# A change to a kernel

A Trainium2 kernel in Tile. Each change is traced through the code before it is run; then its result is given, and at the end why.

## The inputs

From the reference program:

~~~python
D_MODEL = 1024
BATCH = 1
SEQ = 256
DEPTH = 2
N_A_LAYERS = (DEPTH + 1) // 2
N_B_LAYERS = DEPTH - N_A_LAYERS
HEAD_DIM = 64
N_HEADS = D_MODEL // HEAD_DIM
N_KV = 4
GQA_R = N_HEADS // N_KV
KV_DIM = N_KV * HEAD_DIM
NUM_BUCKETS = 32
MAX_DISTANCE = 2048
CMP_BLOCK = 32
CMP_STRIDE = 16
CMP_HIDDEN = 256
SEL_BLOCK = 64
SEL_TOPN = 8
SEL_Q_CHUNK = 16
FORCE_BONUS = 100.0
WIN = 256
BAND_BLOCK = 128
DILATIONS = ((128, 1), (512, 4), (2048, 16))
N_DIL = len(DILATIONS)
FFN_HIDDEN = -(-8 * D_MODEL // (3 * 256)) * 256
RMS_EPS = 1e-6
NEG_INF = -1e30
A_IN_DIM = D_MODEL + 6 * KV_DIM + 3 * N_HEADS
B_Q_DIM = N_DIL * D_MODEL
SHARED_KV_DIM = N_DIL * 2 * KV_DIM
DEPTH_2 = 1
CHUNK = 64
Q_BLOCK = 128
A_HEADS = 8
A_HEAD_DIM = 64
A_WIDTH = A_HEADS * A_HEAD_DIM
IDX_HEADS = 4
IDX_DIM = 64
TOPK_MAX = 256
REL_BUCKETS = 32
REL_MAX_DIST = 128
SSM_GROUPS = 16
SSM_GROUP_CH = 16
SSM_WIDTH = SSM_GROUPS * SSM_GROUP_CH
SSM_STATE = 64
DT_MIN = 0.001
DT_MAX = 0.1
MEM_TOKENS = 256
def setup_inputs(seed=0):
    out = dict(first_inputs(seed))
    for name, value in second_inputs(seed + 1).items():
        if name != "x":
            out[name + "_2"] = value
    return out
def setup_inputs(seed=0):
    import zlib
    import numpy as np
    out = dict(_drawn_inputs(seed))
    spreads = {}
    factors = {'a_b_gate': 2.858,
     'a_pe_k': 4.849,
     'kv_norm': 2.996,
     'ffn1_norm_2': 4.311,
     'mix_norm_2': 3.569,
     'a_q_gain_2': 8.0,
     'a_k_gain_2': 8.0,
     'ssm_lambda_re_2': 64.0,
     'ssm_lambda_im_2': 27.008,
     'ssm_log_dt_2': 29.76,
     'ssm_b_re_2': 38.496,
     'ssm_b_im_2': 37.824,
     'ssm_c_re_2': 39.936,
     'ssm_c_im_2': 36.856,
     'mem_norm_2': 8.0,
     'm_q_gain_2': 8.0,
     'm_k_gain_2': 8.0,
     'ffn2_norm_2': 7.12,
     'final_norm_2': 7.801,
     'rel_bias_2': 3.456}
    for name, (base, spread) in spreads.items():
        noise = np.random.default_rng([zlib.crc32(name.encode()), seed]).standard_normal(out[name].shape)
        drawn = base * np.exp(spread * noise) if base else spread * noise
        out[name] = __import__('jax').numpy.asarray(drawn.astype(out[name].dtype))
    for name, factor in factors.items():
        out[name] = (out[name] * factor).astype(out[name].dtype)
    return out
~~~

## The kernel

This version passes the check below. Parts that the changes do not touch are left out, as marked.

~~~python
import itertools
import math
from contextlib import ExitStack
import numpy as np
import concourse.bass as bass
import concourse.tile as tile
from concourse import mybir
from concourse.bass import ds, ts
F32 = mybir.dt.float32
F32R = mybir.dt.float32r
AF = mybir.ActivationFunctionType
ALU = mybir.AluOpType
AX = mybir.AxisListType
PSUM = bass.MemoryType.PSUM
P = 128
S = 256
D = 1024
KD = D // P
FF = 2816
KF = FF // P
EPS = 1e-6
BIG = 1e30
AHEAD = 400
BEHIND = 100
WARM = 12
NU = 384
GAINS = [
# ... lines 28 to 45 left out
VOFF, NVEC = _layout()
COFF = {}
# ... lines 48 to 51 left out
NCON = _n
def _bucket_causal(d):
    if d < 16:
        return d
    k = 0
    while k < 15 and d ** 16 >= 16 ** 16 * 2 ** (7 * (k + 1)):
        k += 1
    return 16 + k
def _bucket_both(r):
    n = abs(r)
    if n < 8:
        b = n
    else:
        k = 0
        while k < 7 and n * n >= 64 * 2 ** (k + 1):
            k += 1
        b = 8 + k
    return b + (16 if r > 0 else 0)
def _shape_consts():
# ... lines 71 to 77 left out
        for qb in range(2):
# ... lines 79 to 93 left out
    return con, oh.reshape(32, 2 * NU), um.reshape(16, 4 * NU)
def blocks(t):
    return t.rearrange("p (b q) -> p b q", b=2)
def flipped(t):
    return blocks(t)[:, :, ::-1]
class Builder:
    def __init__(self, ctx, tc, A):
        self.ctx, self.tc, self.nc, self.A = ctx, tc, tc.nc, A
        nc = self.nc
        e = ctx.enter_context
        self.cpool = e(tc.tile_pool(name="const", bufs=1))
        self.xpool = e(tc.tile_pool(name="xres", bufs=1))
        self.pad(e(tc.tile_pool(name="pad0", bufs=1)), 192)
        self.xs_pool = e(tc.tile_pool(name="xsplit", bufs=2))
        self.pad(e(tc.tile_pool(name="pad1", bufs=1)), 320)
        self.raw = e(tc.tile_pool(name="raw", bufs=4))
        self.wsp = e(tc.tile_pool(name="wsplit", bufs=4))
        self.tmp = e(tc.tile_pool(name="tmp", bufs=2))
        self.mm = e(tc.tile_pool(name="mm", bufs=2, space=PSUM))
        self.sc = e(tc.tile_pool(name="sc", bufs=2, space=PSUM))
        self.tr = e(tc.tile_pool(name="tr", bufs=2, space=PSUM))
        self.ov = e(tc.tile_pool(name="ov", bufs=2, space=PSUM))
        self.uid = 0
        self.turn = 0
        self.wide = True
        self.vec = self.cpool.tile([P, NVEC], F32, name="vec")
        self.gains = self.cpool.tile([P, KD * len(GAINS)], F32, name="gains")
        nc.scalar.dma_start(self.gains, A["vec"][:, :KD * len(GAINS)])
        self.con = self.cpool.tile([P, NCON], F32, name="con")
        self.ident = self.con[:, COFF["ident"]:COFF["ident"] + P]
        self.ones = self.cpool.tile([P, P], F32, name="ones")
        nc.vector.memset(self.ones, 1.0)
        self.mhalf = self.cpool.tile([P, 16], F32, name="mhalf")
        nc.gpsimd.memset(self.mhalf, -0.5)
        for _ in range(WARM):
            nc.tensor.matmul(self.bank("mm")[:, :P], self.ones, self.ones, start=True, stop=True)
    def rest(self):
        self.nc.sync.dma_start(self.con, self.A["con"])
        self.nc.sync.dma_start(self.vec, self.A["vec"])
    def pad(self, pool, nbytes):
        self.nc.gpsimd.memset(pool.tile([P, nbytes // 4], F32, name="pad"), 0.0)
    def n(self, s):
        self.uid += 1
        return f"{s}_{self.uid}"
    def v(self, name, w):
        o = VOFF[name]
        return self.vec[:, o:o + w]
    def load(self, w, r0, kb, c0, cols, dst=None):
        nc = self.nc
        t = self.raw.tile([P, 8 * 256], F32, tag="raw", name=self.n("raw"))
        v = t[:, :kb * cols].rearrange("p (k c) -> p k c", c=cols)
        nc.sync.dma_start(v, w[r0:r0 + kb * P, c0:c0 + cols].rearrange("(k p) c -> p k c", p=P))
        return v
    def split(self, v, kb, cols):
        nc = self.nc
        h = self.wsp.tile([P, 1024], F32R, tag="wh", name=self.n("wh"))
        l = self.wsp.tile([P, 1024], F32R, tag="wl", name=self.n("wl"))
        hv = h[:, :kb * cols].rearrange("p (k c) -> p k c", c=cols)
        lv = l[:, :kb * cols].rearrange("p (k c) -> p k c", c=cols)
        nc.scalar.activation(hv, v, AF.Copy)
        nc.vector.tensor_tensor(lv, v, hv.bitcast(F32), ALU.subtract)
        return [(hv[:, k], lv[:, k]) for k in range(kb)]
    def units(self, w, K, c0, cols=256, step=8):
        kbs = [min(8, K // P - k) for k in range(0, K // P, 8)]
        raws, r0 = [], 0
        for kb in kbs:
            raws.append((self.load(w, r0, kb, c0, cols), kb))
            r0 += kb * P
        g = P
        while 2 * g <= cols and 2 * g * kbs[0] <= 1024:
            g *= 2
        for c in range(0, cols, g):
            hl = [u for v, kb in raws for k in range(0, kb, step) for u in self.split(v[:, k:min(k + step, kb), c:c + g], min(step, kb - k), g)]
            for i in range(0, g, P):
                yield [(h[:, i:i + P], l[:, i:i + P]) for h, l in hl]
    def ahead(self, units):
        first = next(units)
        return itertools.chain([first], units)
    def wide_units(self, w, K, c0, cols):
        res = []
        n = 1024 // cols
        for k0 in range(0, K // P, 2 * n):
            kb = min(2 * n, K // P - k0)
            v = self.load(w, k0 * P, kb, c0, cols)
            for k in range(0, kb, n):
                m = min(n, kb - k)
                res += self.split(v[:, k:k + m, :], m, cols)
        return res
    def mm3(self, ps, pairs):
        nc = self.nc
        n = len(pairs)
        for i, ((sh, sl), (mh, ml)) in enumerate(pairs):
            nc.tensor.matmul(ps, sh, mh, start=(i == 0), stop=False)
            nc.tensor.matmul(ps, sh, ml, start=False, stop=False)
            nc.tensor.matmul(ps, sl, mh, start=False, stop=(i == n - 1))
    def bank(self, tag):
        return getattr(self, tag).tile([P, 512], F32, tag=tag, name=self.n(tag))
    def take(self):
        tag = "mm"
        if self.wide:
            tag = ("mm", "sc", "tr", "mm", "sc", "tr", "ov")[self.turn % 7]
            self.turn += 1
        return self.bank(tag)
    def proj(self, unit, X):
        o = self.take()[:, :S]
        self.mm3(o, list(zip(unit, X)))
        return o
    def proj_tok(self, wide, X, tb, cols):
        o = self.take()[:, :cols]
        sl = slice(tb * P, tb * P + P)
        self.mm3(o, [((xh[:, sl], xl[:, sl]), w) for (xh, xl), w in zip(X, wide)])
        return o
    def split_act(self, src, name, k, pool=None, flip=False):
        nc = self.nc
        src = flipped(src) if flip else blocks(src)
        pool, pre = (pool, name) if pool else (self.xs_pool, "x")
        h = pool.tile([P, S], F32R, tag=f"{pre}h{k}", name=self.n(name + "h"))
        l = pool.tile([P, S], F32R, tag=f"{pre}l{k}", name=self.n(name + "l"))
        h3, l3 = blocks(h), blocks(l)
        nc.scalar.activation(h3, src, AF.Copy)
        nc.vector.tensor_tensor(l3, src, h3.bitcast(F32), ALU.subtract)
        return h, l
    def gain(self, name, k):
        return self.gains[:, VOFF[name] + k:VOFF[name] + k + 1]
    def gsplit(self, x, g, k):
        nc = self.nc
        h = self.xs_pool.tile([P, S], F32R, tag=f"xh{k}", name=self.n("xh"))
        l = self.xs_pool.tile([P, S], F32R, tag=f"xl{k}", name=self.n("xl"))
        nc.scalar.activation(h, x, AF.Copy, scale=g)
        nc.vector.scalar_tensor_tensor(l, x, g, h.bitcast(F32), ALU.mult, ALU.subtract)
        return h, l
    def sq_begin(self):
        return self.tmp.tile([P, 2, S], F32, tag="sqacc", name=self.n("sqacc"), bufs=1)
    def sq_add(self, acc, x, k, scale=1.0):
        nc = self.nc
        if k == 0:
            nc.scalar.activation(acc[:, 0], x, AF.Square, scale=scale)
        elif k == KD - 1:
            nc.scalar.activation(acc[:, 1], x, AF.Square, scale=scale)
        else:
            s = self.tmp.tile([P, S], F32, tag="sq", name=self.n("sq"), bufs=3)
            nc.scalar.activation(s, x, AF.Square, scale=scale)
            nc.gpsimd.tensor_tensor(acc[:, 0], acc[:, 0], s, ALU.add)
    def sq_sum(self, ps, acc):
        for tb in range(2):
            for i in range(2):
                self.nc.tensor.matmul(ps[:, tb:tb + 1], acc[:, i, tb * P:tb * P + P], self.ones[:, 0:1], start=(i == 0), stop=(i == 1))
    def rms(self, ss):
        nc = self.nc
        v = self.tmp.tile([P, 2], F32, tag="rv", name=self.n("rv"))
        nc.vector.tensor_scalar(v, ss, 1.0 / D, EPS, ALU.mult, ALU.add)
        r = self.tmp.tile([P, 2], F32, tag="rr", name=self.n("rr"), bufs=4)
        nc.gpsimd.tensor_tensor(r, v, self.mhalf[:, 0:2], ALU.pow)
        return r
    def rows(self, r):
        ps = self.bank("ov")[:, :S]
        for tb in range(2):
            self.nc.tensor.matmul(ps[:, tb * P:tb * P + P], r[:, tb:tb + 1].to_broadcast([P, P]), self.ident, start=True, stop=True)
        return ps
    def rows_kept(self, r):
        R = self.tmp.tile([P, S], F32, tag="R", name=self.n("R"))
        self.nc.vector.tensor_copy(R, self.rows(r))
        return R
    def rstd(self, acc):
        ps = self.bank("ov")
        self.sq_sum(ps, acc)
        r = self.rms(ps[:, 0:2])
        return self.rows_kept(r), r
    def norm_all(self, xs, gains):
        acc = self.sq_begin()
        X = [[] for _ in gains]
        with self.tc.high_priority(offset=AHEAD):
            for k in range(KD):
                for i, g in enumerate(gains):
                    X[i].append(self.gsplit(xs[k], self.gain(g, k), k))
            for k in range(KD):
                self.sq_add(acc, xs[k], k)
            R, r = self.rstd(acc)
        return X, R, r
    def norm_twice(self, pool, xs, first, second):
        nc = self.nc
        gg = pool.tile([P, KD], F32, name="gg")
        o1, o2 = VOFF[first], VOFF[second]
        nc.vector.tensor_tensor(gg, self.gains[:, o1:o1 + KD], self.gains[:, o2:o2 + KD], ALU.mult)
        acc, acc2 = self.sq_begin(), pool.tile([P, 2, S], F32, name="sqacc2")
        X = []
        with self.tc.high_priority(offset=AHEAD):
# ... lines 281 to 287 left out
            ss2 = pool.tile([P, 2], F32, name="ss2")
# ... lines 289 to 294 left out
            R = self.rows_kept(r2)
        self.scale(xs, first, self.rows(r1))
        return X, R
    def ffn(self, xs, gain, w_up, w_down, factor, between=None, after=None, skew=0):
        nc, tc = self.nc, self.tc
        with tc.tile_pool(name=self.n("hid"), bufs=1) as hp:
            if skew:
                self.pad(hp, skew)
            if after:
                X, R = self.norm_twice(hp, xs, after, gain)
            else:
                (X,), R, _ = self.norm_all(xs, [gain])
            H = []
            for mp in range(KF // 2):
# ... lines 309 to 312 left out
                for c in range(2):
# ... lines 314 to 316 left out
                    a = hp.tile([P, S], F32, tag="fa", name=self.n("fa"), bufs=2)
                    nc.vector.tensor_tensor(a, pa, R, ALU.mult)
                    b = hp.tile([P, S], F32, tag="fb", name=self.n("fb"), bufs=2)
# ... lines 320 to 322 left out
                    h = hp.tile([P, S], F32R, name=self.n("hh"), tag=f"hh{k}")
                    l = hp.tile([P, S], F32R, name=self.n("hl"), tag=f"hl{k}")
# ... lines 325 to 328 left out
    def out_proj(self, xs, w, K, X, factor):
        nc = self.nc
        for mp in range(4):
            for c, u in enumerate(self.units(w, K, mp * 256)):
                ps = self.proj(u, X)
                m = 2 * mp + c
                nc.vector.scalar_tensor_tensor(xs[m], ps, float(factor), xs[m], ALU.mult, ALU.add)
    def bias_rows(self):
        nc, A = self.nc, self.A
        self.u1 = nc.dram_tensor("u1_scratch", (4, 16, NU), F32, kind="Internal").ap()
        self.u2 = nc.dram_tensor("u2_scratch", (8, NU), F32, kind="Internal").ap()
        with self.tc.tile_pool(name="biasb", bufs=1) as bp:
            oh = bp.tile([32, 2 * NU], F32, name="oh")
            nc.sync.dma_start(oh, A["oh"])
            um = bp.tile([16, 4 * NU], F32, name="um")
            nc.sync.dma_start(um, A["um"])
            rbt = bp.tile([32, 24], F32, name="rbt")
# ... lines 346 to 349 left out
            u = bp.tile([16, 4, NU], F32, name="u1")
# ... lines 351 to 355 left out
            u2 = bp.tile([8, NU], F32, name="u2")
            nc.vector.tensor_scalar(u2, ps2[:8, :NU], -1.0, None, ALU.mult)
            nc.scalar.dma_start(self.u2, u2)
    def bias_tile(self, pool, u, row0, heads, tag, bufs):
        t = pool.tile([P, heads, S], F32, tag=tag, name=self.n("bt"), bufs=bufs)
        src = bass.AP(u.tensor, row0 * NU, [[1, P], [NU, heads], [1, S]])
        self.nc.sync.dma_start(t, src)
        return t
    def pv_transposed(self, pt_pool, Pm, i, width=384):
        nc = self.nc
        ps = self.bank("tr")
        nc.tensor.transpose(ps[:, 0:128], Pm[:, 0:128], self.ident)
        nc.tensor.transpose(ps[:, 128:256], Pm[:, 128:256], self.ident)
        nc.tensor.transpose(ps[:, 256:384], Pm[:, 256:384], self.ident)
        pt = pt_pool.tile([P, width], F32, tag="pt", name=self.n("pt"), bufs=4)[:, :384]
        if i % 4 == 3:
            nc.vector.tensor_copy(pt, ps[:, :384])
        else:
            nc.scalar.activation(pt, ps[:, :384], AF.Copy)
        return pt
    def pv_mm(self, O, i, V, pt, start, stop):
        nc = self.nc
        o = O[64 * i:64 * i + 64]
        nc.tensor.matmul(o[:, 0:256], V[0], pt[:, 0:256], start=start, stop=False, skip_group_check=True)
        nc.tensor.matmul(o[:, 128:256], V[1], pt[:, 256:384], start=False, stop=stop, skip_group_check=True)
    def pv_pair(self, O, V, pts, start, stop):
        nc = self.nc
        for kb, (q0, q1, c0) in enumerate(((0, 256, 0), (128, 256, 256))):
            for i, pt in enumerate(pts):
                nc.tensor.matmul(O[64 * i:64 * i + 64, q0:q1], V[kb], pt[:, c0:c0 + q1 - q0], start=(start and kb == 0), stop=(stop and kb == 1), skip_group_check=True)
    def evac_k(self, dst, ps, R):
        self.nc.vector.tensor_tensor(dst, ps, R, ALU.mult)
    def key_parts(self, pool, ps, R, dst):
        nc = self.nc
        t = pool.tile([P, S], F32, tag="kt", name=self.n("kt"), bufs=2)
        nc.vector.tensor_tensor(t, ps, R, ALU.mult)
        t = blocks(t)
        for gp in range(2):
            h, o = slice(64 * gp, 64 * gp + 64), slice(64 - 64 * gp, 128 - 64 * gp)
            H, L = dst(gp)
            nc.scalar.activation(H[h], t[h], AF.Copy)
            nc.vector.tensor_tensor(L[h], t[h], H[h].bitcast(F32), ALU.subtract)
            nc.scalar.activation(H[o], t[h], AF.Copy)
            nc.gpsimd.tensor_tensor(L[o], t[h], H[h].bitcast(F32), ALU.subtract)
    def query_parts(self, pool, ps, Rn, tags):
        nc = self.nc
        t = pool.tile([P, S], F32, tag="kt", name=self.n("qt"), bufs=2)
        nc.vector.tensor_tensor(flipped(t), blocks(ps), blocks(Rn), ALU.mult)
        res = []
        for i, tag in enumerate(tags):
            h, o = slice(64 * i, 64 * i + 64), slice(64 - 64 * i, 128 - 64 * i)
            q = pool.tile([P, S], F32R, name=self.n("q"), tag=tag, bufs=1)
            nc.scalar.activation(q[h], t[h], AF.Copy)
            nc.vector.tensor_tensor(q[o], t[h], q[h].bitcast(F32), ALU.subtract)
            res.append(q)
        return res
    def nsa(self, xs, first):
        nc, tc, A = self.nc, self.tc, self.A
        w = A["a_w_in"]
        ukc = itertools.chain(*first)
        (X,), R, r = self.norm_all(xs, ["norm_mix0"])
        with tc.high_priority(offset=-BEHIND):
            self.bias_rows()
        with ExitStack() as es:
            ap = es.enter_context(tc.tile_pool(name="nsa", bufs=1))
            Rn = ap.tile([P, S], F32, name="Rn")
            nc.scalar.activation(Rn, R, AF.Copy, scale=-0.125)
            KH = [ap.tile([P, 2, 2, P], F32R, name=f"KH{g}") for g in range(4)]
            KL = [ap.tile([P, 2, 2, P], F32R, name=f"KL{g}") for g in range(4)]
            Kc = ap.tile([P, 4, 32], F32, name="Kcmp")
            nc.gpsimd.memset(Kc, 0.0)
            Vc = ap.tile([P, 4, 4, 64], F32, name="Vc")
            Vs = ap.tile([P, 2, 2, S], F32, name="Vsw")
            G = ap.tile([P, 2, 48], F32, name="gates")
            Gv = G.rearrange("p t (h b) -> p t h b", b=3)
            cm = self.con[:, COFF["cmask"]:COFF["cmask"] + 64].rearrange("p (t n) -> p t n", t=2)
            zos = [ap.tile([P, 2, 4, 32], F32, name=f"zo{i}") for i in range(2)]
            for zo in zos:
                nc.gpsimd.memset(zo, 0.0)
            cp = es.enter_context(tc.tile_pool(name="cmp", bufs=1))
            QP = {g: [] for g in range(4)}
            uq = {}
            def queries(k):
                g, j = divmod(k, 2)
                if j == 0:
                    uq[g] = self.units(w, D, g * 256)
                QP[g] += self.query_parts(ap, self.proj(next(uq[g]), X), Rn, [f"q{g % 2}_{2 * j + i}" for i in range(2)])
            def keys(br, units):
                for mt, u in enumerate(units):
                    self.key_parts(ap, self.proj(u, X), R, lambda gp: (KH[2 * mt + gp][:, :, br], KL[2 * mt + gp][:, :, br]))
            blks, kcs = [], []
            def windows(wi, units):
                nm = "kv"[wi]
                if wi == 0:
                    kcs.append(cp.tile([P, 2, 2, S], F32, name="kcv", tag="kcv"))
# ... lines 451 to 453 left out
                blk = cp.tile([P, 16, 60], F32, name="blk" + nm)
# ... lines 455 to 479 left out
            def hidden(hb, half):
                w1 = [self.load(A["a_w1_" + nm], 1024 * half, 8, 0, 256) for nm in ("k", "v")]
                for c in range(8 * half, 8 * half + 8):
                    for i in range(2):
                        nc.tensor.matmul(hb[64 * i:64 * i + 60, :256], blks[i][:, c, :], w1[i][:, c % 8, :], start=(c == 0), stop=(c == 15), skip_group_check=True)
            def compression(hb):
                h1 = cp.tile([P, 256], F32, name="h1")
# ... lines 487 to 493 left out
                for nm in ("k", "v"):
                    w2[nm] = cp.tile([P, 2, 2, 64], F32, name="w2" + nm)
# ... lines 496 to 498 left out
                h1t = cp.tile([P, 2, 60], F32, name="h1t")
# ... lines 500 to 504 left out
                h1r = cp.tile([P, 2, 4, 4, 32], F32, name="h1r", tag="kcv")
# ... lines 506 to 521 left out
            O = []
            def begin(g):
                st = {"T": self.bias_tile(ap, self.u1, g * 4, 4, "T", 2), "P": {}}
                for nm in ("mst", "den"):
                    st[nm] = ap.tile([P, 4, 2, 2], F32, name=self.n(nm), tag=nm, bufs=2)
                return st
            def scores(g, st, j):
                T, mst, den = st["T"], st["mst"], st["den"]
                for hh in (2 * j, 2 * j + 1):
                    pss = []
                    for qb in range(2):
                        ps = self.bank("sc")[:, :256 * (qb + 1)]
                        for i, K in enumerate((KH, KL)):
                            nc.tensor.matmul(ps, QP[g][hh][:, qb * P:qb * P + P], K[g][:, :qb + 1], start=(i == 0), stop=(i == 1))
                        pss.append(ps.rearrange("p (b r k) -> p b r k", r=2, k=P))
                    for br in range(2):
                        z = ap.tile([P, 384], F32, name=self.n("z"), tag="z", bufs=12)
                        st["P"][hh, br] = z
                        for qb in range(2):
                            nk = 128 * (qb + 1)
                            zz = z[:, 128 * qb:128 * qb + nk]
                            m = mst[:, hh, br, qb:qb + 1]
                            nc.vector.tensor_tensor_reduce(
                                zz.rearrange("p (b k) -> p b k", k=P), pss[qb][:, :, br], T[:, hh, S - nk:S].rearrange("p (b k) -> p b k", k=P),
                                1.0, 3e38, ALU.add, ALU.min, m)
                            nc.scalar.activation(zz, zz, AF.Exp, bias=m, scale=-1.0, accum_out=den[:, hh, br, qb:qb + 1])
            def compressed(g, st):
                T = st["T"]
                zc = ap.tile([P, 2, 4, 15], F32, name=self.n("zc"), tag="zc", bufs=2)
                nc.gpsimd.memset(zc[:, 0, :, 7:15], BIG)
                zo = zos[g % 2]
                bk = self.bank("ov")
                ps, zt = bk[:, 0:S], bk[:, S:2 * S]
                for hh in range(4):
                    nc.tensor.matmul(ps[32 * hh:32 * hh + 32], Kc[:, g], QP[g][hh].bitcast(F32), start=True, stop=True, tile_position=(0, 32 * hh))
                sc = ap.tile([P, S], F32, name=self.n("pc"), tag="pc", bufs=2)
# ... lines 558 to 563 left out
                mc = ap.tile([P, 2, 4], F32, name=self.n("mc"), tag="mc", bufs=2)
                nc.vector.tensor_reduce(mc, zc, AX.X, ALU.min)
                nc.gpsimd.tensor_tensor(zc, mc.unsqueeze(3).to_broadcast([P, 2, 4, 15]), zc, ALU.subtract)
                nc.scalar.activation(zc, zc, AF.Exp)
                nc.gpsimd.tensor_tensor(zc, zc, cm[:, :, 0:15].unsqueeze(2).to_broadcast([P, 2, 4, 15]), ALU.mult)
                nc.vector.tensor_reduce(mc, zc, AX.X, ALU.add)
                nc.vector.tensor_scalar(mc, mc, 1e-30, None, ALU.max)
                nc.vector.reciprocal(mc, mc)
                nc.vector.tensor_tensor(mc, mc, Gv[:, :, 4 * g:4 * g + 4, 0], ALU.mult)
                nc.gpsimd.tensor_tensor(zo[:, :, :, 0:15], zc, mc.unsqueeze(3).to_broadcast([P, 2, 4, 15]), ALU.mult)
                for qb in range(2):
                    nc.tensor.transpose(ps[:, qb * P:qb * P + P], zo[:, qb].rearrange("p h n -> p (h n)"), self.ident)
                pc = ap.tile([P, S], F32, name=self.n("pc"), tag="pc", bufs=2)
                nc.vector.tensor_copy(pc, ps)
                st["pc"] = pc
            def values(g, st, j):
                den = st["den"][:, 2 * j:2 * j + 2]
                nc.vector.reciprocal(den, den)
                nc.vector.tensor_tensor(den, den, Gv[:, :, 4 * g + 2 * j:4 * g + 2 * j + 2, 1:3].rearrange("p t h b -> p h b t"), ALU.mult)
                Op = self.bank("ov")[:, :S]
                ptss = []
                for br in range(2):
                    pts = []
                    for i in range(2):
                        z = st["P"][2 * j + i, br]
                        nc.vector.tensor_scalar(z[:, 0:128], z[:, 0:128], den[:, i, br, 0:1], None, ALU.mult)
                        nc.vector.tensor_scalar(z[:, 128:384], z[:, 128:384], den[:, i, br, 1:2], None, ALU.mult)
                        pts.append(self.pv_transposed(ap, z, br + 2 * i))
                    ptss.append(pts)
                for br in range(2):
                    self.pv_pair(Op, [Vs[:, br, tb, 64 * g:64 * g + 64] for tb in range(2)], ptss[br], br == 0, False)
                nc.tensor.matmul(Op, Vc[:, g, 2 * j:2 * j + 2, :].rearrange("p i d -> p (i d)"), st["pc"], start=False, stop=True, skip_group_check=True)
                O.append(self.split_act(Op, "o", 2 * g + j, flip=True))
            windows(0, ukc)
            windows(1, self.units(w, D, 1280))
            keys(0, self.units(w, D, 1536))
            queries(0)
            keys(1, self.units(w, D, 2048))
            self.wide = False
            st = [begin(0)]
            hb = self.bank("ov")
# ... lines 605 to 608 left out
            compression(hb)
            queries(1)
            compressed(0, st[0])
            scores(0, st[0], 1)
            queries(2)
            values_in(0)
            for k in range(8):
                g, j = divmod(k, 2)
                if k > 1:
                    if j == 0:
                        st.append(begin(g))
                    scores(g, st[g], j)
                if 1 < k < 7:
                    queries(k + 1)
                if k > 1 and j == 0:
                    compressed(g, st[g])
                if k:
                    values((k - 1) // 2, st[(k - 1) // 2], (k - 1) % 2)
            values(3, st[3], 1)
        self.wide = True
        self.out_proj(xs, A["a_w_out"], D, O, 1.0)
    def dilated(self, xs):
        nc, tc, A = self.nc, self.tc, self.A
        (XK, XQ), R, r = self.norm_all(xs, ["kv_norm", "norm_mix1"])
        with tc.tile_pool(name="dil", bufs=1) as ap:
            Rn = ap.tile([P, S], F32, name="Rn1")
            nc.scalar.activation(Rn, R, AF.Copy, scale=-0.125)
            KH = [[ap.tile([P, S], F32R, name=f"KH{d}{g}") for g in range(4)] for d in range(3)]
            KL = [[ap.tile([P, S], F32R, name=f"KL{d}{g}") for g in range(4)] for d in range(3)]
            V = ap.tile([P, 3, 2, S], F32, name="Vd")
            Q, O, Z = {}, [], {}
            def queries(g, d):
                for j, u in enumerate(self.units(A["b_w_q"], D, d * D + g * 256)):
                    for i, q in enumerate(self.query_parts(ap, self.proj(u, XQ), Rn, [f"q{g % 2}_{d}_{2 * j + i}" for i in range(2)])):
                        Q[d, 4 * g + 2 * j + i] = q
            T = {}
            def scores(h):
                g = h // 4
                if h % 2 == 0:
                    for d in range(3):
                        T[d] = self.bias_tile(ap, self.u1, (1 + d) * 16 + h, 2, "T", 6)
                mst = ap.tile([P, 3, 2], F32, name=self.n("mst"), tag="mst", bufs=4)
                den = ap.tile([P, 2, 3], F32, name=self.n("den"), tag="den", bufs=4)
                rden = ap.tile([P, 2], F32, name=self.n("rden"), tag="rden", bufs=4)
                zs = []
                for d in range(3):
                    z = ap.tile([P, 384], F32, name=self.n("z"), tag="z", bufs=9)
                    zs.append(z)
                    bk = self.bank("sc")
                    for qb in range(2):
                        ps = bk[:, qb * S:qb * S + S]
                        for i, K in enumerate((KH, KL)):
                            nc.tensor.matmul(ps, Q[d, h][:, qb * P:qb * P + P], K[d][g], start=(i == 0), stop=(i == 1))
                    for qb in range(2):
                        nk = 128 * (qb + 1)
                        nc.vector.tensor_tensor_reduce(
                            z[:, 128 * qb:128 * qb + nk], bk[:, qb * S:qb * S + nk], T[d][:, h % 2, S - nk:S], 1.0,
                            mst[:, d - 1, qb:qb + 1] if d else 3e38, ALU.add, ALU.min, mst[:, d, qb:qb + 1])
                for d in range(3):
                    for qb in range(2):
                        zz = zs[d][:, 128 * qb:128 * (2 * qb + 1)]
                        nc.scalar.activation(zz, zz, AF.Exp, bias=mst[:, 2, qb:qb + 1], scale=-1.0, accum_out=den[:, qb, d:d + 1])
                nc.vector.tensor_reduce(rden, den, AX.X, ALU.add)
                nc.vector.reciprocal(rden, rden)
                Z[h] = zs, rden
            def values(p):
                g = p // 2
                (z0, r0), (z1, r1) = Z.pop(2 * p), Z.pop(2 * p + 1)
                Op = self.bank("ov")[:, :S]
                def turned(d):
                    return [self.pv_transposed(ap, z[d], 0) for z in (z0, z1)]
                pts = turned(0)
                for d in range(3):
                    nxt = turned(d + 1) if d < 2 else None
                    self.pv_pair(Op, [V[:, d, tb, 64 * g:64 * g + 64] for tb in range(2)], pts, d == 0, d == 2)
                    pts = nxt
                ps = self.bank("tr")[:, :S]
                for tb in range(2):
                    for i, r in enumerate((r0, r1)):
                        nc.tensor.matmul(ps[64 * i:64 * i + 64, tb * P:tb * P + P], r[:, tb:tb + 1].to_broadcast([P, 64]), self.ident, start=True, stop=True, skip_group_check=True)
                Rd = ap.tile([P, S], F32, name=self.n("Rd"), tag="kt", bufs=2)
                nc.scalar.activation(Rd, ps, AF.Copy)
                o = ap.tile([P, S], F32, name=self.n("od"), tag="kt", bufs=2)
                nc.vector.tensor_tensor(o, Op, Rd, ALU.mult)
                O.append(self.split_act(o, "o", p, flip=True))
            for d in range(3):
                for mt, u in enumerate(self.units(A["kv_w"], D, d * 512)):
                    self.key_parts(ap, self.proj(u, XK), R, lambda gp: (blocks(KH[d][2 * mt + gp]), blocks(KL[d][2 * mt + gp])))
                wv = self.wide_units(A["kv_w"], D, d * 512 + 256, 256)
                for tb in range(2):
                    ps = self.proj_tok(wv, XK, tb, 256)
                    nc.vector.tensor_scalar(V[:, d, tb, :], ps, r[:, tb:tb + 1], None, ALU.mult)
            self.wide = False
            for d in range(3):
                queries(0, d)
            for h in range(16):
                scores(h)
                if h % 4 < 3 and h < 12:
                    queries(h // 4 + 1, h % 4)
                if h and h % 2 == 0:
                    values(h // 2 - 1)
            values(7)
        self.wide = True
        self.out_proj(xs, A["b_w_out"], D, O, 1.0)
    def final(self, xs, gain):
        acc = self.sq_begin()
        with self.tc.high_priority(offset=AHEAD):
            for k in range(KD):
                self.sq_add(acc, xs[k], k)
            ps = self.bank("ov")
            self.sq_sum(ps, acc)
            R = self.rows(self.rms(ps[:, 0:2]))
        self.scale(xs, gain, R)
    def scale(self, xs, gain, R):
        for k in range(KD):
            self.nc.vector.scalar_tensor_tensor(xs[k], xs[k], self.gain(gain, k), R, ALU.mult, ALU.mult)
    def exp_exact(self, pool, dst, x, n, tag):
        nc = self.nc
        xc = pool.tile([P, n], F32, name=self.n("ex"), tag=tag + "x")
        kf = pool.tile([P, n], F32, name=self.n("ek"), tag=tag + "k")
        p = pool.tile([P, n], F32, name=self.n("ep"), tag=tag + "p")
        bits = pool.tile([P, n], mybir.dt.int32, name=self.n("eb"), tag=tag + "b")
        nc.vector.tensor_scalar(xc, x, -87.0, 88.0, ALU.max, ALU.min)
        nc.vector.tensor_scalar(kf, xc, 1.4426950408889634, 12582912.0, ALU.mult, ALU.add)
        nc.vector.tensor_scalar(kf, kf, -12582912.0, None, ALU.add)
        nc.vector.scalar_tensor_tensor(xc, kf, -0.693359375, xc, ALU.mult, ALU.add)
        nc.vector.scalar_tensor_tensor(xc, kf, 2.12194440e-4, xc, ALU.mult, ALU.add)
        nc.vector.tensor_scalar(bits, kf, 127.0, 8388608.0, ALU.add, ALU.mult)
        nc.vector.tensor_scalar(p, xc, 1.0 / 5040, None, ALU.mult)
        for c in (1.0 / 720, 1.0 / 120, 1.0 / 24, 1.0 / 6, 0.5, 1.0):
            nc.vector.scalar_tensor_tensor(p, p, c, xc, ALU.add, ALU.mult)
        nc.vector.scalar_tensor_tensor(dst, p, 1.0, bits.bitcast(F32), ALU.add, ALU.mult)
    def s5_consts(self, pool):
        nc = self.nc
        t = {}
        def new(nm):
            t[nm] = pool.tile([P, 8], F32, name="s5" + nm)
            return t[nm]
        lr, li = self.v("lam_re", 8), self.v("lam_im", 8)
        V = nc.vector
# ... lines 749 to 753 left out
        V.tensor_scalar(n, th, 1.0 / (2 * math.pi), 12582912.0, ALU.mult, ALU.add)
        V.tensor_scalar(n, n, -12582912.0, None, ALU.add)
        c1 = 6.28125
        c2 = float(np.float32(2 * math.pi - c1).view(np.uint32) & np.uint32(0xFFFFF000))
# ... lines 758 to 765 left out
        nc.scalar.activation(c, a, AF.Sin)
        ar, ai, den, fr, fi, q = (new(x) for x in ("ar", "ai", "den", "fr", "fi", "q"))
        V.tensor_tensor(ar, mag, c, ALU.mult)
        V.tensor_scalar(ar, ar, -1.0, None, ALU.add)
        V.tensor_tensor(ai, mag, s, ALU.mult)
        V.tensor_tensor(den, lr, lr, ALU.mult)
        V.tensor_tensor(q, li, li, ALU.mult)
        V.tensor_tensor(den, den, q, ALU.add)
        V.reciprocal(den, den)
        V.tensor_tensor(fr, ar, lr, ALU.mult)
        V.tensor_tensor(q, ai, li, ALU.mult)
        V.tensor_tensor(fr, fr, q, ALU.add)
        V.tensor_tensor(fr, fr, den, ALU.mult)
        V.tensor_tensor(fi, ai, lr, ALU.mult)
        V.tensor_tensor(q, ar, li, ALU.mult)
        V.tensor_tensor(fi, fi, q, ALU.subtract)
        V.tensor_tensor(fi, fi, den, ALU.mult)
        return t
    def s5_prepare(self, keep):
        nc, tc = self.nc, self.tc
        V, G = nc.vector, nc.gpsimd
        self.rot = nc.dram_tensor("rot_scratch", (8, P, 2, S), F32, kind="Internal").ap()
        self.bt = nc.dram_tensor("bt_scratch", (2, 2, P, 512), F32, kind="Internal").ap()
        self.s5_mag = keep.tile([P, 8], F32, name="s5mag")
        self.s5_zc = keep.tile([P, 8, 3, 32], F32, name="s5zc")
        G.memset(self.s5_zc, 0.0)
        def vw(nm, a):
            o = VOFF[nm] + 64 * a
            return self.vec[:, o:o + 64].rearrange("p (s c) -> p s c", c=16)
        with tc.tile_pool(name="s5pre", bufs=1) as pool:
            def new(nm, shape):
                return pool.tile(shape, F32, name=self.n(nm), tag=nm)
# ... lines 798 to 804 left out
            for a in range(2):
                sl = slice(4 * a, 4 * a + 4)
                Z = new("Z", [P, 2, 640])
# ... lines 808 to 824 left out
                CS = new("CS", [P, 4, 2, S])
# ... lines 826 to 833 left out
                L = 1
# ... lines 835 to 851 left out
    def s5(self, pool, ypool, us):
        nc = self.nc
        V, G = nc.vector, nc.gpsimd
        Y = []
        for a in range(2):
            BT = pool.tile([P, 2, 512], F32, name=self.n("BT"), tag="BT", bufs=1)
            nc.sync.dma_start(BT, self.bt[a].rearrange("i p c -> p i c"))
            yp = self.bank("ov")[:, :S]
            for b in range(4):
                s = 4 * a + b
                def new(nm):
                    return pool.tile([P, S], F32, name=self.n(nm), tag=nm, bufs=2)
                CS = pool.tile([P, 2, S], F32, name=self.n("CSr"), tag="CSr", bufs=2)
# ... lines 865 to 886 left out
            y = pool.tile([P, S], F32, name=self.n("y"), tag="y", bufs=1)
# ... lines 888 to 892 left out
    def mem_norm(self, keep):
        nc = self.nc
        acc = self.sq_begin()
        self.XM = []
        for k in range(KD):
            m = keep.tile([P, S], F32, name=self.n("mem"), tag="mem", bufs=2)
            nc.scalar.dma_start(m, self.A["memT"][k * P:(k + 1) * P, :])
            self.XM.append(self.gsplit(m, self.gain("mem_norm_2", k), k))
            self.sq_add(acc, m, k)
        Rm, self.rm = self.rstd(acc)
        self.Rm = keep.tile([P, S], F32, name="Rm")
        nc.scalar.activation(self.Rm, Rm, AF.Copy)
    def mem_project(self, keep):
        nc, A = self.nc, self.A
        self.mk = []
        for i, u in enumerate(self.units(A["w_mem_kv_2"], D, 0)):
            x = keep.tile([P, S], F32, name=f"mk{i}", tag="mem", bufs=2)
            nc.vector.tensor_tensor(x, self.proj(u, self.XM), self.Rm, ALU.mult)
            self.mk.append(x)
        wv = self.wide_units(A["w_mem_kv_2"], D, 256, 256)
        self.MV = keep.tile([P, 2, S], F32, name="MV")
        for tb in range(2):
            ps = self.proj_tok(wv, self.XM, tb, 256)
            nc.vector.tensor_scalar(self.MV[:, tb, :], ps, self.rm[:, tb:tb + 1], None, ALU.mult)
    def mem_keys(self, keep):
        nc = self.nc
        self.KM = KM = keep.tile([P, 2, 2, S], F32, name="KM")
# ... lines 920 to 930 left out
    def head_ss(self, ps, col, x):
        nc = self.nc
        sq = self.tmp.tile([P, S], F32, tag="sq", name=self.n("sq"), bufs=3)
        nc.scalar.activation(sq, x, AF.Square)
        bo = self.con[:, COFF["bones"]:COFF["bones"] + 2]
        for tb in range(2):
            nc.tensor.matmul(ps[:, tb * 16 + col:tb * 16 + col + 2], sq[:, tb * P:tb * P + P], bo, start=True, stop=True)
    def head_rstd(self, pool, ps, n):
        nc = self.nc
        v = pool.tile([P, 2, n], F32, name=self.n("hv"), tag="hv", bufs=2)
        nc.vector.tensor_scalar(v, ps[:, 0:32].rearrange("p (t c) -> p t c", t=2)[:, :, :n], 1.0 / 64, EPS, ALU.mult, ALU.add)
        r = pool.tile([P, 2, n], F32, name=self.n("hr"), tag="hr", bufs=2)
        nc.gpsimd.tensor_tensor(r, v, self.mhalf[:, 0:1].unsqueeze(2).to_broadcast([P, 2, n]), ALU.pow)
        return r
    def head_rows(self, pool, r, col):
        nc = self.nc
        ps = self.bank("tr")
        for tb in range(2):
            b = pool.tile([P, 2, 64], F32, name=self.n("hb"), tag="hb", bufs=2)
            nc.vector.tensor_copy(b, r[:, tb, col:col + 2].unsqueeze(2).to_broadcast([P, 2, 64]))
            nc.tensor.matmul(ps[:, tb * P:tb * P + P], b.rearrange("p i d -> p (i d)"), self.ident, start=True, stop=True)
        return ps[:, :S]
    def mixer(self, xs):
        nc, tc, A = self.nc, self.tc, self.A
        V, G = nc.vector, nc.gpsimd
        w = A["w_in_2"]
        (X,), R, _ = self.norm_all(xs, ["mix_norm_2"])
        with ExitStack() as es:
            mp = es.enter_context(tc.tile_pool(name="mix", bufs=1))
            def new(nm, shape, pool=mp):
                return pool.tile(shape, F32, name=self.n(nm), tag=nm)
            def evac(nm, u, pool=mp, view=blocks):
                x = new(nm, [P, S], pool)
                V.tensor_tensor(view(x), blocks(self.proj(u, X)), blocks(R), ALU.mult)
                return x
            s5 = ExitStack()
            sp = s5.enter_context(tc.tile_pool(name="s5", bufs=1))
# ... lines 968 to 971 left out
            KI = new("KI", [P, 2, S])
# ... lines 973 to 976 left out
            wf = self.tmp.tile([P, S], F32, tag="sq", name="wf", bufs=3)
# ... lines 978 to 983 left out
            VA = new("VA", [P, 2, 64])
# ... lines 985 to 999 left out
            KA = new("KA", [P, 2, S])
# ... lines 1001 to 1016 left out
            KM, MV = self.KM, self.MV
            with s5:
                Y = self.s5(sp, mp, us)
            def gate(j):
                for c in range(2 * j, 2 * j + 2):
                    for u in self.units(w, D, 1476 + c * 256):
                        gt = mp.tile([P, S], F32, name=self.n("sg"), tag="sg", bufs=24)
                        V.tensor_tensor(gt, self.proj(u, X), R, ALU.mult)
                        nc.scalar.activation(gt, gt, AF.Tanh, scale=0.5)
                        yield gt
# ... lines 1027 to 1029 left out
            ap = es.enter_context(tc.tile_pool(name="att2", bufs=1))
            OA, OM = [], []
            for p in range(2):
                Op = self.bank("ov")[:, :S]
                st = ap.tile([P, 2, 2, 2], F32, name=self.n("stm"), tag="stm", bufs=2)
                zs = [ap.tile([P, 512], F32, name=self.n("zm"), tag="z", bufs=4) for _ in range(2)]
# ... lines 1036 to 1043 left out
                for i in range(2):
# ... lines 1045 to 1051 left out
                    pt = ap.tile([P, 512], F32, tag="pt", name=self.n("ptm"), bufs=4)
# ... lines 1053 to 1059 left out
            pen = ap.tile([P, 384], F32, name="pen")
            sco = ap.tile([P, 384], F32, name="sco")
# ... lines 1062 to 1064 left out
            for qb in range(2):
                nk = 128 * (qb + 1)
                s_ = sco[:, 128 * qb:128 * qb + nk]
                for p in range(2):
                    ps = self.bank("sc")
                    nc.tensor.matmul(ps[:, :2 * nk], qi[p][:, qb * P:qb * P + P], KI[:, :, 0:nk], start=True, stop=True)
                    rel = ap.tile([P, 512], F32, name=self.n("rel"), tag="rel", bufs=2)
# ... lines 1072 to 1074 left out
                m8 = ap.tile([P, 8], F32, name=self.n("m8"), tag="m8", bufs=2)
# ... lines 1076 to 1079 left out
            for p in range(4):
                Op = self.bank("ov")[:, :S]
                st = ap.tile([P, 2, 4], F32, name=self.n("st"), tag="st", bufs=3)
                zs = [ap.tile([P, 512], F32, name=self.n("z"), tag="z", bufs=4) for _ in range(2)]
                T2 = self.bias_tile(ap, self.u2, 2 * p, 2, "T2", 2)
                bp = ap.tile([P, 2, 384], F32, name=self.n("bp"), tag="bp", bufs=1)
# ... lines 1086 to 1105 left out
            M = []
            for m4 in range(0, KD, 4):
                uga = self.units(A["w_glu_2"], 256, m4 * P, 512)
                ugb = self.units(A["w_glu_2"], 256, D + m4 * P, 512)
                for gt in G1[m4:m4 + 4]:
                    pb = self.proj(next(ugb), Y)
                    sb = mp.tile([P, S], F32, name=self.n("sb"), tag="sb", bufs=2)
# ... lines 1113 to 1122 left out
            MX = []
# ... lines 1124 to 1131 left out
STAGES = ["nsa", "ffn0", "dil", "ffn1", "fin1", "ffn1_2", "mix", "ffn2_2", "fin2"]
def body(tc, A, out, stages=None):
    stages = stages or STAGES
    with ExitStack() as ctx:
# ... lines 1136 to 1138 left out
        for k in range(KD):
            x = b.xpool.tile([P, S], F32, name=f"x{k}")
# ... lines 1141 to 1148 left out
        for s in stages:
            if s in ("ffn1", "fin1", "ffn1_2", "mix") and late is None:
                late = ctx.enter_context(tc.tile_pool(name="late", bufs=1))
# ... lines 1152 to 1163 left out
                def between():
                    if "ffn1" not in stages:
                        b.mem_norm(late)
                        b.mem_project(late)
                    b.mem_keys(late)
                    b.s5_prepare(late)
# ... lines 1170 to 1183 left out
def _pack(I):
    f = np.float32
    def cols(v):
        return np.ascontiguousarray(np.asarray(v, f).reshape(-1, P).T)
    A = {}
    vec = np.zeros((P, NVEC), f)
    def put(name, a):
        vec[:, VOFF[name]:VOFF[name] + a.shape[1]] = a
# ... lines 1192 to 1214 left out
    def states(a):
        return np.ascontiguousarray(np.asarray(a, f).reshape(8, P, 16).transpose(1, 0, 2).reshape(P, 128))
# ... lines 1217 to 1225 left out
        A[n] = np.asarray(I[n], f)
# ... lines 1227 to 1229 left out
        A[n] = np.asarray(I[n][0], f)
# ... lines 1231 to 1234 left out
def kernel(**inputs):
# ... lines 1236 to 1239 left out
    feed, A = {}, {}
    for name, a in arrays.items():
        A[name] = nc.dram_tensor(f"in_{name}_dram", a.shape, mybir.dt.from_np(a.dtype), kind="ExternalInput").ap()
        feed[f"in_{name}_dram"] = a
    out = nc.dram_tensor("out_0_dram", (D, S), F32, kind="ExternalOutput").ap()
# ... lines 1245 to 1249 left out
~~~

## The check

Each version is built for the chip and then run in the instruction-level simulator with its race detector on. The run must end, and the outputs must be finite and agree with the reference within bounds. A version can fail by a data race, a semaphore race, a deadlock, NaN or inf, wrong values, a read of memory that it has not written, or a refusal by the build. The simulator fills memory that was never written with NaN and refuses most reads of bytes that still belong to an earlier tile. Tile gives a tile its slot at its first write; tiles of one tag take their slots in the order in which the code first writes them, while other ready work may be reordered; a deadlock over slots is found when the kernel is built.

## Change 1, to the kernel above

~~~diff
--- before.py
+++ after.py
@@ -637,10 +637,18 @@
             KL = [[ap.tile([P, S], F32R, name=f"KL{d}{g}") for g in range(4)] for d in range(3)]
             V = ap.tile([P, 3, 2, S], F32, name="Vd")
             Q, O, Z = {}, [], {}
-            def queries(g, d):
-                for j, u in enumerate(self.units(A["b_w_q"], D, d * D + g * 256)):
-                    for i, q in enumerate(self.query_parts(ap, self.proj(u, XQ), Rn, [f"q{g % 2}_{d}_{2 * j + i}" for i in range(2)])):
-                        Q[d, 4 * g + 2 * j + i] = q
+            def queries(p, d):
+                for u in self.units(A["b_w_q"], D, d * D + p * P, P):
+                    for i, q in enumerate(self.query_parts(ap, self.proj(u, XQ), Rn, [f"q{p % 2}_{d}_{i}" for i in range(2)])):
+                        Q[d, 2 * p + i] = q
+            def keys(d, mt):
+                for u in self.units(A["kv_w"], D, d * 512 + mt * P, P):
+                    self.key_parts(ap, self.proj(u, XK), R, lambda gp: (blocks(KH[d][2 * mt + gp]), blocks(KL[d][2 * mt + gp])))
+            def vals(d):
+                wv = self.wide_units(A["kv_w"], D, d * 512 + 256, 256)
+                for tb in range(2):
+                    ps = self.proj_tok(wv, XK, tb, 256)
+                    nc.vector.tensor_scalar(V[:, d, tb, :], ps, r[:, tb:tb + 1], None, ALU.mult)
             T = {}
             def scores(h):
                 g = h // 4
@@ -648,12 +656,9 @@
                     for d in range(3):
                         T[d] = self.bias_tile(ap, self.u1, (1 + d) * 16 + h, 2, "T", 6)
                 mst = ap.tile([P, 3, 2], F32, name=self.n("mst"), tag="mst", bufs=4)
-                den = ap.tile([P, 2, 3], F32, name=self.n("den"), tag="den", bufs=4)
-                rden = ap.tile([P, 2], F32, name=self.n("rden"), tag="rden", bufs=4)
-                zs = []
+                den = ap.tile([P, 2], F32, name=self.n("den"), tag="den", bufs=4)
+                z = ap.tile([P, 3, 384], F32, name=self.n("z"), tag="z", bufs=4)
                 for d in range(3):
-                    z = ap.tile([P, 384], F32, name=self.n("z"), tag="z", bufs=9)
-                    zs.append(z)
                     bk = self.bank("sc")
                     for qb in range(2):
                         ps = bk[:, qb * S:qb * S + S]
@@ -662,21 +667,19 @@
                     for qb in range(2):
                         nk = 128 * (qb + 1)
                         nc.vector.tensor_tensor_reduce(
-                            z[:, 128 * qb:128 * qb + nk], bk[:, qb * S:qb * S + nk], T[d][:, h % 2, S - nk:S], 1.0,
+                            z[:, d, 128 * qb:128 * qb + nk], bk[:, qb * S:qb * S + nk], T[d][:, h % 2, S - nk:S], 1.0,
                             mst[:, d - 1, qb:qb + 1] if d else 3e38, ALU.add, ALU.min, mst[:, d, qb:qb + 1])
-                for d in range(3):
-                    for qb in range(2):
-                        zz = zs[d][:, 128 * qb:128 * (2 * qb + 1)]
-                        nc.scalar.activation(zz, zz, AF.Exp, bias=mst[:, 2, qb:qb + 1], scale=-1.0, accum_out=den[:, qb, d:d + 1])
-                nc.vector.tensor_reduce(rden, den, AX.X, ALU.add)
-                nc.vector.reciprocal(rden, rden)
-                Z[h] = zs, rden
+                for qb in range(2):
+                    zz = z[:, :, 128 * qb:128 * (2 * qb + 1)]
+                    nc.scalar.activation(zz, zz, AF.Exp, bias=mst[:, 2, qb:qb + 1], scale=-1.0, accum_out=den[:, qb:qb + 1])
+                nc.vector.reciprocal(den, den)
+                Z[h] = z, den
             def values(p):
                 g = p // 2
                 (z0, r0), (z1, r1) = Z.pop(2 * p), Z.pop(2 * p + 1)
                 Op = self.bank("ov")[:, :S]
                 def turned(d):
-                    return [self.pv_transposed(ap, z[d], 0) for z in (z0, z1)]
+                    return [self.pv_transposed(ap, z[:, d], 0) for z in (z0, z1)]
                 pts = turned(0)
                 for d in range(3):
                     nxt = turned(d + 1) if d < 2 else None
@@ -692,21 +695,23 @@
                 nc.vector.tensor_tensor(o, Op, Rd, ALU.mult)
                 O.append(self.split_act(o, "o", p, flip=True))
             for d in range(3):
-                for mt, u in enumerate(self.units(A["kv_w"], D, d * 512)):
-                    self.key_parts(ap, self.proj(u, XK), R, lambda gp: (blocks(KH[d][2 * mt + gp]), blocks(KL[d][2 * mt + gp])))
-                wv = self.wide_units(A["kv_w"], D, d * 512 + 256, 256)
-                for tb in range(2):
-                    ps = self.proj_tok(wv, XK, tb, 256)
-                    nc.vector.tensor_scalar(V[:, d, tb, :], ps, r[:, tb:tb + 1], None, ALU.mult)
-            self.wide = False
+                keys(d, 0)
             for d in range(3):
                 queries(0, d)
+            self.wide = False
             for h in range(16):
+                p, i = divmod(h, 2)
                 scores(h)
-                if h % 4 < 3 and h < 12:
-                    queries(h // 4 + 1, h % 4)
-                if h and h % 2 == 0:
-                    values(h // 2 - 1)
+                if h == 0:
+                    for d in range(3):
+                        vals(d)
+                if p < 7:
+                    for d in ((0, 1), (2,))[i]:
+                        queries(p + 1, d)
+                if i and 1 <= p <= 3:
+                    keys(p - 1, 1)
+                if p and i == 0:
+                    values(p - 1)
             values(7)
         self.wide = True
         self.out_proj(xs, A["b_w_out"], D, O, 1.0)
~~~

### Trace

1. The diff, hunk by hunk.
 - Hunk 1: `queries(p, d)` now works on one head pair, 128 columns of `b_w_q`, with tags `q{p % 2}_{d}_{i}`. New `keys(d, mt)` takes 128 columns of `kv_w`, and new `vals(d)` writes `V[:, d, tb, :]`.
 - Hunk 2: `den` becomes [P, 2], `rden` goes, and `z` becomes one [P, 3, 384] tile with bufs=4 in place of three [P, 384] tiles with bufs=9.
 - Hunk 3: the reduce writes `z[:, d, ...]`. There is one Exp per `qb` over a 3-D view, with `accum_out=den[:, qb:qb + 1]`. `turned` indexes `z[:, d]`.
 - Hunk 4: key group `mt = 0` is computed before the head loop. `vals` moves into h = 0, `keys(p - 1, 1)` into h = 3, 5, 7, and `queries(p + 1, d)` is spread over both heads of a pair. `self.wide = False` moves after the first queries.

2. Shapes of the narrow units. `units(..., P)` has cols = 128, kbs = [8] and g = 128, since `2 * g <= cols` is false. `split` gets 8*128 = 1024 columns, exactly the `wh` tile, and one unit is yielded. `raw` holds 1024 of its 2048 columns. These fit.

3. Head indexing. The old column was `g * 256` plus 128*j and the old head 4g+2j+i. With p = 2g+j the new column p*128 and head 2p+i are the same. `scores(h)` reads `K[d][h // 4]`. For h = 0..7, g is 0 or 1, written by `keys(d, 0)` through `KH[d][2 * mt + gp]`. For h = 8..15, g is 2 or 3, written by `keys(0,1)` at h = 3, `keys(1,1)` at h = 5 and `keys(2,1)` at h = 7. Every key is written in code order before `scores` reads it.

4. Query slots. `queries(p + 1, d)` reuses the tags of pair p-1, whose `scores(2p-2)` and `scores(2p-1)` are already emitted. At p = 1, pair 2 replaces pair 0, read at h = 0 and 1. At p = 6, pair 7 replaces pair 5. Closed by the order of `scores(h)` before `queries(p + 1, d)`.

5. The merged Exp. For qb = 0 the view is `z[:, :, 0:128]`, and for qb = 1 it is `z[:, :, 128:384]`. The three dilations write exactly those ranges. The bias `mst[:, 2, qb:qb + 1]` is the last of the chained minima and is common to all d. The Trainium skill's page on activation tables says that the accumulator output adds the results along the free dim, so one [P, 1] sum should replace three partial sums plus the reduce. The reciprocal in place on `den` then equals the old `rden`. `r0[:, tb:tb + 1]` still has the right shape.

6. z lifetimes. Pair p-1 is consumed by `values(p - 1)` at h = 2p, after `scores(2p)` has taken a slot. At most three of four are live, so that tag alone has room.

7. Moved reads of `XK`: which buffers hold it? `norm_all` calls `gsplit` for two gains at each k, and `gsplit` allocates `tag=f"xh{k}"` and `tag=f"xl{k}"` in `xs_pool`, which has `bufs=2`. So for each k both slots are taken: one by `XK[k]`, one by `XQ[k]`. `split_act(o, "o", p, flip=True)` passes no pool, so `(self.xs_pool, "x")` applies and O[p] is written into tags `xh{p}` and `xl{p}`. O[0] therefore needs either `XK[0]` or `XQ[0]` to be released.

8. When are they released? `proj(u, XK)` zips over all eight k, so every `keys` call reads `XK[0]`. Before the change, the last reader of `XK` came ahead of the head loop, so O[p] got that slot. Now the last reader is `keys(2, 1)` at h = 7. `XQ[0]` is read until `queries(7, 2)` at h = 13. `values(0)`, at h = 2, writes O[0], and `values(1)`, at h = 4, writes O[1]. So O[0] must wait for work emitted five heads later. Is that only a delay, since other ready work may be reordered, or a cycle?

9. What does O[0] hold while it waits? `values` makes `Rd` with `tag="kt", bufs=2` and `o` with `tag="kt", bufs=2`. `o` is read by `split_act`, so it stays live until O[0]'s two writes have run. `key_parts` and `query_parts` also take their `t` from `tag="kt"` in the same pool `ap`. First writes of the tag in code order from h = 2 are:
 - h = 2: `queries(2,0)`, `queries(2,1)`, Rd0, o0.
 - h = 3: `queries(2,2)`, `keys(0,1)`.
 - h = 4: `queries(3,0)`, `queries(3,1)`, Rd1, o1.
 - h = 5: `queries(3,2)`, `keys(1,1)`.
 - h = 6: `queries(4,0)`, `queries(4,1)`, Rd2, o2.
 - h = 7: `queries(4,2)`, `keys(2,1)`.

10. Running the two slots. o0 takes one and cannot let go. If any free slot may be used, the other serves `queries(2,2)`, `keys(0,1)`, `queries(3,0)`, `queries(3,1)` and then Rd1 in turn. o1 is written by `nc.vector.tensor_tensor(o, Op, Rd, ALU.mult)`, which reads Rd1, so Rd1 is live until o1 is written. o1 then needs a third slot while o0 and Rd1 hold both.

11. Can anything free o0? It needs O[0], which needs `XK[0]` released, which needs `keys(2,1)`. That call's `t` is a `kt` tile first written after o1 in code order. Tiles of one tag are first written in code order, so `keys(2,1)` cannot go ahead of o1. The ring is o1 → o0 → O[0] → XK[0] → `keys(2,1)` → o1. The `XQ[0]` alternative is later still. If slots were taken in strict turn, the stall would come sooner.

12. Remaining places. `vals(d)` at h = 0 writes `V` before `values(0)` at h = 2 reads it. `keys(d, 0)` and `queries(0, d)` run while `wide` is true, so `take` may use the "sc", "tr" and "ov" banks, each released by its evacuation. `vals` then uses "mm". z grows from 9*1536 = 13824 to 4*4608 = 18432 bytes, while the q tags fall from 24 to 12 tiles of 1024 bytes, a net drop of 7680. Lines 1136 to 1183 of `body` are left out but cannot alter this ring, because every line of it is printed.

13. Weighing. Indices, shapes and sums hold up. The one fault is the slot cycle between `xh0` and `kt`, which follows from code order and fixed buffer counts and holds on every schedule. The build's scheduling is expected to find no slot for o1 and to report a deadlock before any simulation.

Verdict before the run: it deadlocks (chance of passing: 3 in 100).

### Result

The version deadlocked.

~~~text
DeadlockException: Deadlock detected!
Tile oh_885_5289 (needed by I-5291, InstActivation from kernel.py::213) is waiting for a slot of tag 'xh0' of pool 'xsplit' (bufs=2); all of that tag's slots are held by xh_710_4389, xh_712_4393.
Tile od_943_5567 (needed by I-5568, InstTensorTensor from kernel.py::695) is waiting for a slot of tag 'kt' of pool 'dil' (bufs=2); all of that tag's slots are held by Rd_942_5565, od_884_5287.
Tile bt_1077_6199 (needed by I-6200, InstDMACopy from kernel.py::362) is waiting for a slot of tag 'T' of pool 'dil' (bufs=6); all of that tag's slots are held by bt_1023_5960, bt_1024_5962, bt_1025_5964, bt_964_5680, bt_965_5682, bt_966_5684.
Tile mm_976_5719 (needed by I-5720, InstMatmult from kernel.py::186) is waiting for a slot of tag 'mm' of pool 'mm' (bufs=2); all of that tag's slots are held by mm_955_5606, mm_962_5645.
Tile wh_1033_5995 (needed by I-5997, InstActivation from kernel.py::153) is waiting for a slot of tag 'wh' of pool 'wsplit' (bufs=4); all of that tag's slots are held by wh_1012_5882, wh_1019_5921, wh_974_5715, wh_981_5754.
Tile raw_1093_6271 (needed by I-6272, InstDMACopy from kernel.py::145) is waiting for a slot of tag 'raw' of pool 'raw' (bufs=4); all of that tag's slots are held by raw_1032_5993, raw_1039_6032, raw_1070_6160, raw_1086_6232.
If the tiles on a line above must be live at the same time, raise bufs= for their tag or give some of them another tag.
  line 1250, in kernel: with tile.TileContext(nc, schedule_with_timeline_sim=True) as tc:
~~~

## Trying a fix

Steps 7 to 11 found this ring. `oh_885` waits for `xh0`, held by `xh_710` and `xh_712`, and `od_943` waits for `kt`, held by `Rd_942` and `od_884`. A repair must end `XK`'s reads before `values(0)`; h = 1 does so inside the head loop and needs no space.

~~~diff
--- before.py
+++ after.py
@@ -709,6 +709,7 @@
                     for d in ((0, 1), (2,))[i]:
                         queries(p + 1, d)
-                if i and 1 <= p <= 3:
-                    keys(p - 1, 1)
+                if h == 1:
+                    for d in range(3):
+                        keys(d, 1)
                 if p and i == 0:
                     values(p - 1)
~~~

All reads of `XK` now stand before h = 2, so each O[p] can take the slot that `XK[p]` leaves, while `XQ[p]` keeps the other until h = 13. The `kt` tiles of the three calls come before o0 and wait for nothing later. No tile is added. What remains unproved is whatever the deadlock hid, such as the merged Exp, whose `accum_out` must sum both free dimensions. It looks sound. Chance of passing: 88 in 100.

The patched version passed the check.

The run confirms that with `XK`'s last read at h = 1 the kernel builds and the merged Exp agrees within bounds; the patched version was not run on a chip. The patch cures the fault. The "must" in the text before the patch is too strict: the ring needs `keys(2, 1)` to come after o1 in code order, so by step 10's count of slots it would be enough for the late keys to stand before `values(1)`, which was not tried either. The patch gives up the spread of the second key group over h = 3, 5 and 7. Another place to mend is O: tags of its own in a pool that outlives `ap` would leave the keys spread, for 16 tiles of 1024 bytes, and it was not tried.

## Why change 1 failed

The deciding rule, stated with the check, is that tiles of one tag are first written in code order: a tile that waits for a slot holds back every later tile of its tag, the one whose work would free that slot included. Before the change these lines were protected by the whole key loop standing ahead of the heads, so `XK` had its last read before O[0] asked for a slot.

On a chip. The build stops while the instructions are being ordered, so no program exists and nothing reaches a chip.

The trace in hindsight. Steps 7 to 11 decided it, and they hold. The message prints two links of the ring, the wait on `xh0` and the wait on `kt`; the link through `keys(2, 1)` is read from the code. Recounted: h = 3, 5 and 7 for the late keys, h = 13 for the last query, z from 13824 to 18432 bytes, net drop 7680. The result settles step 10's condition, since the second slot did serve the tiles between o0 and Rd1; strict turns, which step 11 mentions, would have stopped at `keys(0, 1)`. Step 12 overstates what is left out of `body`, since parts of lines 1136 to 1183 are printed, but nothing rests on that. The pass of the patched version shows no second fault behind the deadlock.

To carry over. When a change moves the last read of a tile to a later point, list which later tiles share its tag. Then check whether the write that waits for that slot keeps a slot of another tag that the moved read needs, directly or through the order of that tag's tiles.
